# Hybrid mixer layers, then modulated latent and sliding-window attention blocks

A Trainium2 kernel in raw Bass, and a series of changes to it. Each change is traced through the code, then its result is given.

Each engine runs its own program, and hand-written semaphore counts order them. The sync engine streams weight panels into a ring of four SBUF buffers, and the tensor engine frees each slot by raising `panels_used`. A norm passes through the scalar engine's squares, a tensor-engine sum in `bank[7]`, a square root with `eps` and the vector engine's reciprocal into `rstd`. Feed-forward tiles alternate between two PSUM and SBUF slots: the scalar engine evacuates or activates them, and the vector engine writes products into `ff`. Dependent vector instructions pass through `link`, which counts `dve_step`, or wait on a named semaphore.

## The inputs

The reference program's inputs, by name, type and shape:

~~~text
x: float32 [1, 256, 1024]
attn_norm_w: float32 [2, 1024]
w_in: float32 [2, 1024, 2964]
ssd_conv_w: float32 [2, 4, 1024]
ssd_conv_b: float32 [2, 1024]
ssd_dt_bias: float32 [2, 8]
ssd_a_log: float32 [2, 8]
ssd_d: float32 [2, 8]
ssd_norm_w: float32 [2, 512]
sc_conv_w: float32 [2, 3, 256]
cmp_k_pos: float32 [2, 32, 64]
cmp_k_w1: float32 [2, 2048, 128]
cmp_k_w2: float32 [2, 128, 64]
cmp_v_pos: float32 [2, 32, 64]
cmp_v_w1: float32 [2, 2048, 128]
cmp_v_w2: float32 [2, 128, 64]
w_out: float32 [2, 1024, 1024]
ffn_norm_w: float32 [2, 1024]
ffn_w_up: float32 [2, 1024, 5504]
ffn_conv_w: float32 [2, 3, 5504]
ffn_conv_b: float32 [2, 5504]
ffn_w_down: float32 [2, 2752, 1024]
final_norm_w: float32 [1024]
c_2: float32 [1, 1024]
ctx_2: float32 [1, 256, 1024]
c_ctx_2: float32 [1024]
mod_w_2: float32 [2, 1024, 9216]
mod_b_2: float32 [2, 9216]
norm_g_2: float32 [2, 3, 1024]
final_norm_g_2: float32 [1024]
ffn_w_in_2: float32 [2, 2, 1024, 5632]
ffn_w_out_2: float32 [2, 2, 2816, 1024]
mla_w_down_2: float32 [1, 1024, 832]
mla_q_norm_2: float32 [1, 512]
mla_kv_norm_2: float32 [1, 256]
mla_w_uq_2: float32 [1, 512, 1536]
mla_w_ukv_2: float32 [1, 256, 2048]
mla_w_o_2: float32 [1, 1024, 1024]
swa_w_qkv_2: float32 [1, 1024, 1536]
swa_sink_2: float32 [1, 16]
swa_w_o_2: float32 [1, 1024, 1024]
na_w_qkv_2: float32 [0, 1024, 3072]
na_rpb_2: float32 [0, 16, 15, 31]
na_w_o_2: float32 [0, 1024, 1024]
diff_w_qkv_2: float32 [0, 1024, 3072]
diff_lambda_2: float32 [0, 4, 64]
diff_norm_g_2: float32 [0, 128]
diff_w_o_2: float32 [0, 1024, 1024]
~~~

## The kernel

This version passes the check below. Parts that the changes do not touch are left out, as marked.

~~~python
from contextlib import ExitStack
import concourse.bass as bass
import numpy as np
from concourse import mybir
F32 = mybir.dt.float32
ALU = mybir.AluOpType
ACT = mybir.ActivationFunctionType
AXX = mybir.AxisListType.X
P = 128
DM = 1024
KD = DM // P
T = 256
EPS = 1e-6
NEG = -1e30
LAYERS = 2
HEADS, HDIM, GROUPS, STATE = 8, 64, 2, 128
INNER = HEADS * HDIM
XBC = INNER + 2 * GROUPS * STATE
SC = 256
FF1, FF1_TILES = 2752, 22
CMP_BLOCK, CMP_STRIDE, N_CMP = 32, 16, 15
TM = HEADS + 64 + 64 + 12
U_KCVC, U_KS, U_KW, U_Q, U_SCB, U_SCC, U_SCH, U_XBC, U_Z, U_TILES = 0, 1, 2, 3, 5, 7, 9, 11, 19, 23
PAD = 3
UW = PAD + T
FF2_TILES = 22
N_MOD = 9
MLA_HEADS, SWA_HEADS, SWA_KV = 8, 16, 4
RING = 4
PANEL = 3072
MODW = 384
MOD_PANELS = LAYERS * N_MOD * DM // MODW
STREAM = [("mod", MOD_PANELS, KD * MODW)]
for _l in range(LAYERS):
    STREAM += [(f"l{_l}_in0", 1, KD * (P + TM)), (f"l{_l}_in", 11, 2 * KD * P), (f"l{_l}_cmp", 2, 16 * P),
               (f"l{_l}_out", 4, 2 * KD * P), (f"l{_l}_up", FF1_TILES, 2 * KD * P), (f"l{_l}_down", KD, FF1_TILES * P)]
STREAM += [("m0_upa", FF2_TILES, 2 * KD * P), ("m0_downa", KD, FF2_TILES * P),
           ("mla_down", 4, 2 * KD * P), ("mla_pair", 4, 2560), ("mla_o", 4, 2 * KD * P),
           ("m0_upb", FF2_TILES, 2 * KD * P), ("m0_downb", KD, FF2_TILES * P),
           ("m1_upa", FF2_TILES, 2 * KD * P), ("m1_downa", KD, FF2_TILES * P),
           ("swa_qkv", 7, 2 * KD * P), ("swa_o", 4, 2 * KD * P),
           ("m1_upb", FF2_TILES, 2 * KD * P), ("m1_downb", KD, FF2_TILES * P)]
FIRST_PANEL, _at = {}, 0
for _name, _count, _ in STREAM:
    FIRST_PANEL[_name] = _at
    _at += _count
def table(widths):
    out, at = {}, 0
    for name, w in widths:
        out[name] = (at, w)
        at += w
    return out, at
PARAMS, PARAM_W = table(
    [(f"{n}{l}", w) for l in range(LAYERS) for n, w in (
        ("attn_norm", KD), ("ffn_norm", KD), ("conv_w", 32), ("conv_b", 8), ("dt_bias", HEADS), ("a_log", HEADS),
        ("d_skip", 4), ("ssd_norm", 4), ("sc_w", 6), ("pos", CMP_BLOCK), ("k_w2", P), ("v_w2", 64),
        ("ffn_conv", FF1_TILES * 8))]
    + [("final1", KD), ("cond", KD * 2), ("mod_norm", LAYERS * 3 * KD), ("mod_b", LAYERS * N_MOD * KD),
       ("final2", KD), ("q_norm", 4), ("kv_norm", 2), ("sink", SWA_HEADS)])
CONSTS, CONST_W = table([("ident", P), ("tri", 2 * T), ("rot", P), ("cos1", T), ("sin1", T), ("cos2", T), ("sin2", T),
                         ("causal", 2 * T), ("decay_mask", 384), ("cmp_add", 32), ("cmp_keep", 32),
                         ("window", 2 * T), ("head_pick", HEADS * P)])
class Tally:
    def __init__(self):
        self.at = {}
    def take(self, name, n):
        base = self.at.get(name, 0)
        self.at[name] = base + n
        return base
class Chain:
    def __init__(self, eng, sem):
        self.eng, self.sem, self.n, self.extra = eng, sem, 0, 0
    def __call__(self, ins):
        self.n += 1
        ins.then_inc(self.sem, 1)
        self.eng.wait_ge(self.sem, self.extra + self.n)
def turns(eng, count, unroll, body, chain=None, links=0, peel=0):
    full = count // unroll
    for n in range(peel * unroll):
        body(n, n % unroll, n // unroll)
    at = chain.n if chain else 0
    with eng.Fori(peel, full) as i:
        if chain:
            chain.extra = (i - peel) * (links * unroll) if peel else i * (links * unroll)
        for j in range(unroll):
            body(i * unroll + j, j, i)
    if chain:
        assert chain.n - at == links * unroll
        chain.n, chain.extra = at + links * unroll * (full - peel), 0
    for n in range(full * unroll, count):
        body(n, n % unroll, n // unroll)
def two_blocks(nc, xT, ctxT, params_d, consts_d, weights, out_d):
    ctx = ExitStack()
    with ctx:
        def sb(name, shape):
            return ctx.enter_context(nc.sbuf_tensor("sb_" + name, shape, F32))
        sems = {}
        def S(name):
            if name not in sems:
                sems[name] = ctx.enter_context(nc.semaphore(name))
            return sems[name]
        ring = [sb(f"ring{s}", [P, PANEL]) for s in range(RING)]
        res = sb("res", [P, KD, 2 * T])
        h = sb("h", [P, KD, 2 * T])
        mid = sb("mid", [P, 22 * 512])
        params = sb("params", [P, PARAM_W])
        consts = sb("consts", [P, CONST_W])
        modT = sb("modT", [P, LAYERS * N_MOD * KD, 2])
        cond = sb("cond", [P, KD * 2])
        mod_row = sb("mod_row", [2, 2, MODW])
        sq = sb("sq", [P, 2, 2 * T])
        eps = sb("eps", [P, 1])
        root_warm = sb("root_warm", [P, 1])
        rms_of = sb("rms_of", [P, 2 * T])
        rstd = sb("rstd", [P, 2 * T])
        inv = {n: sb(f"inv{n}", [P, P]) for n in (1024, 512, 256)}
        ucv = sb("ucv", [P, 2, 2, 2 + T])
        cva = sb("cva", [P, 2, T])
        sil = sb("sil", [P, 2, 2 * T])
        sbS = sb("sbS", [P, 2, 512])
        sbP = sb("sbP", [P, 2, 512])
        sbPT = sb("sbPT", [P, 2, 512])
        sbPC = sb("sbPC", [P, 2, 16])
# ... lines 124 to 137 left out
        bank = [ctx.enter_context(nc.psum_tensor(f"bank{b}", [P, 512], F32)) for b in range(8)]
        def par(name, a=0, b=None):
            at, w = PARAMS[name]
            return params[:, at + a:at + (w if b is None else b)]
        def con(name, a=0, b=None):
            at, w = CONSTS[name]
            return consts[:, at + a:at + (w if b is None else b)]
        def region(at, *shape):
            n = int(np.prod(shape))
            v = mid[:, at:at + n]
            return (v.rearrange("p (a b) -> p a b", a=shape[0]) if len(shape) == 2 else v), at + n
        ident = con("ident")
        ff = mid[:, :].rearrange("p (n t) -> p n t", n=22)
        U, at = region(0, U_TILES, UW)
# ... lines 152 to 170 left out
        def mod(l, c, k, s):
            q = (l * N_MOD + c) * KD + k
            return modT[:, q, s:s + 1]
        def streams(n):
            return [(s, s * T) for s in range(n // T)]
        block = ctx.enter_context(nc.Block())
        @block.sync
        def _(sp):
            sp.dma_start(params[:, :], params_d).then_inc(S("params_in"), 16)
            sp.dma_start(consts[:, :], consts_d).then_inc(S("consts_in"), 16)
            sp.dma_start(res[:, :, 0:T], xT).then_inc(S("x_in"), 16)
            sp.dma_start(res[:, :, T:2 * T], ctxT).then_inc(S("ctx_in"), 16)
            sp.sem_inc(S("panels_used"), RING)
            for name, count, width in STREAM:
                g0 = FIRST_PANEL[name]
                def load(n, j, i):
                    sp.wait_ge(S("panels_used"), n + (g0 + 1))
                    slot = (g0 + j) % RING
                    sp.dma_start(ring[slot][:, 0:width], weights[name][n]).then_inc(S(f"landed{slot}"), 16)
                if count >= 2 * RING:
                    turns(sp, count, RING, load)
                else:
                    for n in range(count):
                        load(n, n % RING, n // RING)
            sp.wait_ge(S("final_out"), KD)
            sp.dma_start(out_d, h[:, :, 0:T]).then_inc(S("stored"), 16)
            sp.wait_ge(S("stored"), 16)
        @block.gpsimd
        def _(pool):
            for n in inv:
                nc.gpsimd.memset(inv[n][:, :], 1.0 / n).then_inc(S("fills"), 1)
            nc.gpsimd.memset(eps[:, :], EPS).then_inc(S("fills"), 1)
            nc.gpsimd.memset(ucv[:, :, :, 0:2], 0.0).then_inc(S("fills"), 1)
        @block.tensor
        def _(pe):
            tally = Tally()
            take = tally.take
            def mm(out, lhsT, rhs, start, stop):
                return nc.tensor.matmul(out, lhsT, rhs, start=start, stop=stop, skip_group_check=True)
            def panel(name, n, j, i):
                g = FIRST_PANEL[name] + j
                pe.wait_ge(S(f"landed{g % RING}"), i * 16 + (g // RING + 1) * 16)
                return ring[g % RING]
            def panel_at(name, n):
                return panel(name, n, n % RING, n // RING)
            def norm(K, N, const):
                b = take("norm_sq", K)
                c = take("rms_done", 1)
                if c:
                    pe.wait_ge(S("rms_done"), c)
                for k in range(K):
                    pe.wait_ge(S("norm_sq"), b + k + 1)
                    last = mm(bank[7][:, 0:N], inv[const][:, :], sq[:, k % 2, 0:N], k == 0, k == K - 1)
                    last.then_inc(S("norm_sum"), 1)
            pe.wait_ge(S("cond_ready"), 1)
            pe.wait_ge(S("consts_in"), 16)
            def mod_cols(n, j):
                pe.wait_ge(S("mod_row"), n + 1)
                pe.wait_ge(S("mod_vec"), n + 1)
                for t in range(3):
                    last = mm(bank[2 + j % 2][:, 2 * t:2 * t + 2], mod_row[0:2, j % 2, t * P:(t + 1) * P],
                              ident[0:2, 0:2], True, True)
                last.then_inc(S("mod_cols"), 1)
            pe.sem_inc(S("mod_vec"), 2)
            def mod_panel(n, j, i):
                w = panel("mod", n, j, i)
                if not (isinstance(n, int) and n < 2):
                    pe.wait_ge(S("mod_row"), n - 1)
                for k in range(KD):
                    last = mm(bank[j % 2][0:2, 0:MODW], cond[:, 2 * k:2 * k + 2], w[:, k * MODW:(k + 1) * MODW],
                              k == 0, k == KD - 1)
                last.then_inc(S("panels_used"), 1)
                if not (isinstance(n, int) and n == 0):
                    mod_cols(n - 1, (j - 1) % RING)
            turns(pe, MOD_PANELS, RING, mod_panel, peel=1)
            mod_cols(MOD_PANELS - 1, (MOD_PANELS - 1) % 2)
            def project(name, N, K=KD):
                b = take("res_done", KD)
                for n in range(KD // 2):
                    w = panel_at(name, n)
                    for t in range(2):
                        m = 2 * n + t
                        if m >= 2:
                            pe.wait_ge(S("res_done"), b + m - 1)
                        for k in range(K):
                            last = mm(bank[4 + t][:, 0:N], w[:, (t * K + k) * P:(t * K + k + 1) * P],
                                      h[:, k, 0:N], k == 0, k == K - 1)
                        last.then_inc(S("panels_used" if t else "half_panel"), 1)
            def down(name, N):
                b = take("res_done", KD)
                for_first = b
                def tile(n, j, i):
                    w = panel(name, n, j, i)
                    if not (isinstance(n, int) and n < 2):
                        pe.wait_ge(S("res_done"), n + (for_first - 1))
                    for k in range(22):
                        last = mm(bank[4 + j % 2][:, 0:N], w[:, k * P:(k + 1) * P], ff[:, k, 0:N], k == 0, k == 21)
                    last.then_inc(S("panels_used"), 1)
                turns(pe, KD, RING, tile, peel=1)
            def ffn1(name):
                b = take("up_evac", FF1_TILES)
                hb = take("norm_h", KD)
                pe.wait_ge(S("norm_h"), hb + KD)
                def tile(n, j, i):
                    w = panel(name + "_up", n, j, i)
                    if not (isinstance(n, int) and n < 2):
                        pe.wait_ge(S("up_evac"), n + (b - 1))
                    for half in range(2):
                        for k in range(KD):
                            last = mm(bank[j % 2][:, half * T:(half + 1) * T],
                                      w[:, (half * KD + k) * P:(half * KD + k + 1) * P], h[:, k, 0:T],
                                      k == 0, k == KD - 1)
                    last.then_inc(S("panels_used"), 1)
                turns(pe, FF1_TILES, RING, tile, peel=1)
                m = take("ff_mid", FF1_TILES)
                pe.wait_ge(S("ff_mid"), m + FF1_TILES)
                down(name + "_down", T)
            def ffn2(up, dn, N):
                hb = take("norm_shifted", KD * (N // T))
                pe.wait_ge(S("norm_shifted"), hb + KD * (N // T))
                m = take("ff_mid", FF2_TILES)
                def tile(n, j, i):
                    w = panel(up, n, j, i)
                    if not (isinstance(n, int) and n < 2):
                        pe.wait_ge(S("ff_mid"), n + (m - 1))
                    for half in range(2):
                        for k in range(KD):
                            last = mm(bank[2 * (j % 2) + half][:, 0:N],
                                      w[:, (half * KD + k) * P:(half * KD + k + 1) * P], h[:, k, 0:N],
                                      k == 0, k == KD - 1)
                    last.then_inc(S("panels_used"), 1)
                turns(pe, FF2_TILES, RING, tile, peel=1)
                pe.wait_ge(S("ff_mid"), m + FF2_TILES)
                down(dn, N)
            def attention(units, scores, flips, products, shared=False):
# ... lines 306 to 323 left out
            def mixers(l):
                L = f"l{l}"
# ... lines 326 to 360 left out
                mm(bank[5][0:HEADS, T:2 * T], a[:, 0, :], tri[:, 0, :], True, False)
                mm(bank[5][0:HEADS, T:2 * T], a[:, 1, :], tri[:, 1, :], False, True).then_inc(S("cumulated"), 1)
                tk = take("tpos_ready", 1)
                pe.wait_ge(S("tpos_ready"), tk + 1)
# ... lines 365 to 375 left out
                mm(bank[6][:, 0:N_CMP], par(f"k_w2{l}"), hid[:, 0, :], True, True)
                mm(bank[6][0:N_CMP, 64:128], hid[:, 1, :], par(f"v_w2{l}"), True, True).then_inc(S("cmp_kv"), 1)
                x = take("xbc_ready", 8)
                pe.wait_ge(S("xbc_ready"), x + 8)
# ... lines 380 to 384 left out
                for g in range(GROUPS):
                    B, C = xc[:, 4 + g, :], xc[:, 6 + g, :]
# ... lines 387 to 391 left out
                def where(u):
                    hh, b = u // 2, u % 2
                    return slice(64 * (hh % 2), 64 * (hh % 2) + 64), hh, b
# ... lines 395 to 406 left out
                def products(u):
# ... lines 408 to 413 left out
                    return last
                ahead, turn, product = attention(8, scores, flips, products, shared=True)
                ahead(0)
                for u in range(9):
# ... lines 418 to 427 left out
                def spread(hh):
                    if hh >= 2:
                        pe.wait_ge(S("ssd_diff"), y + hh - 1)
                    mm(bank[hh % 2][:, 0:T], con("head_pick", hh * P, (hh + 1) * P)[0:HEADS, :], acsT[:, :],
                       True, True).then_inc(S("ssd_spread"), 1)
                spread(0)
                spread(1)
                for hh in range(HEADS):
# ... lines 436 to 438 left out
                    o = bank[2 + t % 2]
                    if hh % 2 == 0 and t >= 2:
                        pe.wait_ge(S("ssd_out"), yo + t - 1)
                    mm(o[rows, 0:T], xdt[:, 0, hh * 64:(hh + 1) * 64], sbP[:, hh % 2, 0:T], True, False)
                    mm(o[rows, P:T], xdt[:, 1, hh * 64:(hh + 1) * 64], sbP[:, hh % 2, T:384], False,
                       True).then_inc(S("ssd_y"), 1)
                    if hh + 2 < HEADS:
                        spread(hh + 2)
                norm(4, T, 512)
                m = take("mixed", 6)
                pe.wait_ge(S("mixed"), m + 6)
                project(L + "_out", T)
            pe.wait_ge(S("fills"), 5)
            for l in range(LAYERS):
                mixers(l)
                norm(KD, T, 1024)
                ffn1(f"l{l}")
            norm(KD, T, 1024)
            norm(KD, 2 * T, 1024)
            ffn2("m0_upa", "m0_downa", 2 * T)
            norm(KD, 2 * T, 1024)
            hb = take("norm_shifted", 2 * KD)
# ... lines 461 to 471 left out
            pe.wait_ge(S("lat_evac"), d + 4)
            mm(bank[4][:, 0:T], con("rot"), dpj[:, 6, 0:T], True, True).then_inc(S("rotated"), 1)
            norm(4, 2 * T, 512)
            norm(2, 2 * T, 256)
            pe.wait_ge(S("lat_normed"), 6)
            def pair_tiles(p):
                w = panel_at("mla_pair", p)
# ... lines 479 to 501 left out
            def pair_rot(p):
                qn, qr, qrot, kn, vv = pairs[p % 2]
                pe.wait_ge(S("pair_evac"), 7 * p + 6)
                mm(bank[3][:, 0:T], con("rot"), qr[:, 0:T], True, True).then_inc(S("pair_rot"), 1)
            def mla_scores(u):
                p, hh, b = u // 8, u // 4 % 2, u % 4
# ... lines 508 to 512 left out
                A = bank[u % 2]
# ... lines 514 to 519 left out
            def mla_flips(u):
                for c in range(4 if u % 4 < 2 else 2):
                    last = nc.tensor.transpose(bank[4 + u % 2][:, c * P:(c + 1) * P],
                                               sbP[:, u % 2, c * P:(c + 1) * P], ident)
                return last
# ... lines 525 to 590 left out
            def swa_scores(u):
                hh, b = u // 2, u % 2
                rows, q = slice(64 * (hh % 2), 64 * (hh % 2) + 64), slice(b * P, (b + 1) * P)
                A = bank[u % 2]
                mm(A[:, 0:T], sq_qrot[rows, hh // 2, q], sq_k[rows, hh // 4, 0:T], True, True)
                return mm(A[:, T:2 * T], sq_q[rows, hh // 2, q], sq_k[rows, hh // 4, T:2 * T], True, True)
            def swa_flips(u):
                for c in range(4):
                    last = nc.tensor.transpose(bank[4 + u % 2][:, c * P:(c + 1) * P],
                                               sbP[:, u % 2, c * P:(c + 1) * P], ident)
                return last
            def swa_products(u):
# ... lines 603 to 624 left out
        def _(act):
            take = Tally().take
            panels = FIRST_PANEL
            def run(out, in_, func, **kw):
                return nc.scalar.activation(out, in_, func, **kw)
            def panel_done(name, n):
                act.wait_ge(S("panels_used"), n + (panels[name] + RING + 1))
            def squares(K, src, N, ready=None):
                b = take("norm_sum", K)
                run(root_warm[:, :], eps[:, :], ACT.Sqrt)
                for k in range(K):
                    if ready:
                        ready(k)
                    if b + k >= 2:
                        act.wait_ge(S("norm_sum"), b + k - 1)
                    run(sq[:, k % 2, 0:N], src(k), ACT.Square).then_inc(S("norm_sq"), 1)
                act.wait_ge(S("norm_sum"), b + K)
                c = take("rms_done", 1)
                if c:
                    act.wait_ge(S("rstd_ready"), c)
                run(rms_of[:, 0:N], bank[7][:, 0:N], ACT.Sqrt, bias=eps[:, :]).then_inc(S("rms_done"), 1)
            def res_tile(N):
                b = take("res_done", KD)
                return lambda k: act.wait_ge(S("res_done"), b + k + 1)
            def res_norm(N, ready):
                squares(KD, lambda k: res[:, k, 0:N], N, ready)
            def shifts(l, c, N):
                b = take("norm_scaled", KD * (N // T))
                n = 0
                for k in range(KD):
                    for s, at in streams(N):
                        n += 1
                        act.wait_ge(S("norm_scaled"), b + n)
                        run(h[:, k, at:at + T], h[:, k, at:at + T], ACT.Identity,
                            bias=mod(l, c, k, s)).then_inc(S("norm_shifted"), 1)
            def ffn1(name):
                b = take("ff_mid", FF1_TILES)
                g = take("gate_ready", FF1_TILES)
                u = take("up_evac", FF1_TILES)
                def tile(n, j, i):
                    panel_done(name + "_up", n)
                    if not (isinstance(n, int) and n < 2):
                        act.wait_ge(S("ff_mid"), n + (b - 1))
                    run(ucv[:, j % 2, :, 2:2 + T], bank[j % 2][:, :].rearrange("p (a t) -> p a t", a=2),
                        ACT.Copy).then_inc(S("up_evac"), 1)
                    act.wait_ge(S("gate_ready"), n + (g + 1))
                    run(sil[:, j % 2, 0:T], cva[:, 0, :], ACT.Silu).then_inc(S("gate_act"), 1)
                turns(act, FF1_TILES, 2, tile, peel=1)
            def ffn2(name, N):
                b = take("ff_mid", FF2_TILES)
                def tile(n, j, i):
                    panel_done(name, n)
                    if not (isinstance(n, int) and n < 2):
                        act.wait_ge(S("ff_mid"), n + (b - 1))
                    run(sil[:, j % 2, 0:N], bank[2 * (j % 2)][:, 0:N], ACT.Silu).then_inc(S("gate_act"), 1)
                turns(act, FF2_TILES, 2, tile, peel=1)
            def mixers(l, ready):
                L = f"l{l}"
                res_norm(T, ready)
                panel_done(L + "_in0", 0)
                run(U[:, U_KCVC, PAD:UW], bank[6][:, 0:T], ACT.Copy).then_inc(S("in_evac"), 1)
                for tb in range(2):
                    last = run(tm[:, tb, :], bank[2 + tb][:, 0:TM], ACT.Copy)
                last.then_inc(S("in_evac"), 1)
                def pair(n, j, i):
                    panel_done(L + "_in", n)
                    run(U[:, bass.ds(n * 2 + 1, 2), PAD:UW], bank[j % 2][:, :].rearrange("p (a t) -> p a t", a=2),
                        ACT.Copy).then_inc(S("in_evac"), 1)
                e = take("in_evac", 13)
                turns(act, 11, 2, pair)
                act.wait_ge(S("in_evac"), e + 13)
                x = take("dt_raw", 1)
                act.wait_ge(S("dt_raw"), x + 1)
                run(dtw[:, 1, :], dtw[:, 0, :], ACT.Exp, scale=-1.0).then_inc(S("dt_exp"), 1)
                run(gate[:, :, :], tm[:, :, 136:148], ACT.Exp, scale=-1.0).then_inc(S("dt_exp"), 1)
                run(ea[:, :], par(f"a_log{l}"), ACT.Exp).then_inc(S("dt_exp"), 1)
                x = take("xbc_conv", 8)
                for t in range(8):
                    act.wait_ge(S("xbc_conv"), x + t + 1)
                    run(xc[:, t, :], xc[:, t, :], ACT.Silu).then_inc(S("xbc_ready"), 1)
                run(U[:, U_Z:U_Z + 4, PAD:UW], U[:, U_Z:U_Z + 4, PAD:UW], ACT.Silu).then_inc(S("z_ready"), 1)
                panel_done(L + "_cmp", 1)
                for r in range(2):
                    run(hid[:, r, :], bank[6 + r][:, 0:N_CMP], ACT.Gelu_apprx_tanh).then_inc(S("hid_ready"), 1)
                b = take("att", 8)
                def exps(u):
                    act.wait_ge(S("att_max"), b + u + 1)
                    if u >= 2:
                        act.wait_ge(S("att_flips"), b + u - 1)
                    for r in range(2):
                        run(sbP[:, u % 2, r * T:(r + 1) * T], sbS[:, u % 2, r * T:(r + 1) * T], ACT.Exp,
                            bias=stat[:, u % 2, 3 + r:4 + r], scale=0.125, accum_out=stat[:, u % 2, 6 + r:7 + r])
                    run(sbPC[:, u % 2, 0:N_CMP], sbPC[:, u % 2, 0:N_CMP], ACT.Exp,
                        bias=stat[:, u % 2, 5:6], scale=0.125).then_inc(S("att_exp"), 1)
                def copies(u):
                    act.wait_ge(S("att_flips"), b + u + 1)
                    if u >= 2:
                        act.wait_ge(S("att_prod"), b + u - 1)
                    run(sbPCT[0:N_CMP, u % 2, :], bank[2 + u % 2][0:N_CMP, P:2 * P], ACT.Copy)
                    run(sbPT[:, u % 2, :], bank[4 + u % 2][:, :], ACT.Copy).then_inc(S("att_turned"), 1)
                exps(0)
                for u in range(8):
                    if u < 7:
                        exps(u + 1)
                    copies(u)
                y = take("ssd", HEADS)
                for hh in range(HEADS):
                    act.wait_ge(S("ssd_diff"), y + hh + 1)
                    if hh >= 2:
                        act.wait_ge(S("ssd_y"), y + hh - 1)
                    run(sbP[:, hh % 2, 0:384], sbS[:, hh % 2, 0:384], ACT.Exp).then_inc(S("ssd_exp"), 1)
                o = take("ssd_out", 4)
                squares(4, lambda k: yss[:, k, :], T, lambda k: act.wait_ge(S("ssd_out"), o + k + 1))
            act.wait_ge(S("fills"), 5)
            act.wait_ge(S("params_in"), 16)
            run(cond[:, :], par("cond"), ACT.Silu).then_inc(S("cond_ready"), 1)
            def mod_row_copy(n, j, i):
                panel_done("mod", n)
                if not (isinstance(n, int) and n < 2):
                    act.wait_ge(S("mod_cols"), n - 1)
                run(mod_row[0:2, j % 2, :], bank[j % 2][0:2, 0:MODW], ACT.Copy).then_inc(S("mod_row"), 1)
            turns(act, MOD_PANELS, 2, mod_row_copy, peel=1)
            act.wait_ge(S("x_in"), 16)
            ready = None
            for l in range(LAYERS):
                mixers(l, ready)
                res_norm(T, res_tile(T))
# ... lines 752 to 781 left out
            def attention(b, units, width, scores_at, scale, between=None):
                def exps(u):
# ... lines 784 to 786 left out
                    W = width(u)
                    run(sbP[:, u % 2, 0:W], scores_at(u)[:, 0:W], ACT.Exp, bias=stat[:, u % 2, 1:2], scale=scale,
                        accum_out=stat[:, u % 2, 2:3]).then_inc(S("att_exp"), 1)
                def copies(u):
# ... lines 791 to 793 left out
                    W = width(u)
# ... lines 795 to 826 left out
            def swa_exps(u):
                act.wait_ge(S("att_max"), b + u + 1)
                if u >= 2:
                    act.wait_ge(S("att_flips"), b + u - 1)
                run(sbP[:, u % 2, :], sbS[:, u % 2, :], ACT.Exp, bias=stat[:, u % 2, 1:2], scale=0.125,
                    accum_out=stat[:, u % 2, 2:3])
                run(stat[:, u % 2, 3:4], par("sink", u // 2, u // 2 + 1), ACT.Exp,
                    bias=stat[:, u % 2, 1:2]).then_inc(S("att_exp"), 1)
            def swa_copies(u):
                act.wait_ge(S("att_flips"), b + u + 1)
                if u >= 2:
                    act.wait_ge(S("att_prod"), b + u - 1)
                run(sbPT[:, u % 2, :], bank[4 + u % 2][:, :], ACT.Copy).then_inc(S("att_turned"), 1)
# ... lines 840 to 847 left out
            res_norm(T, res_tile(T))
        @block.vector
        def _(dve):
            take = Tally().take
            link = Chain(dve, S("dve_step"))
            V = nc.vector
            def panel_done(name, n):
                dve.wait_ge(S("panels_used"), n + (FIRST_PANEL[name] + RING + 1))
            def rms(K, N):
                c = take("rms_done", 1)
                dve.wait_ge(S("rms_done"), c + 1)
                V.reciprocal(rstd[:, 0:N], rms_of[:, 0:N]).then_inc(S("rstd_ready"), 1)
                dve.wait_ge(S("rstd_ready"), c + 1)
            def normed(K, N, src, dst, gain, sem):
                rms(K, N)
                for k in range(K):
                    V.scalar_tensor_tensor(dst(k), src(k), gain(k), rstd[:, 0:N], ALU.mult,
                                           ALU.mult).then_inc(S(sem), 1)
            def norm_mod(l, c, N):
                rms(KD, N)
                for k in range(KD):
                    for s, at in streams(N):
                        V.scalar_tensor_tensor(h[:, k, at:at + T], res[:, k, at:at + T], mod(l, c + 1, k, s),
                                               rstd[:, at:at + T], ALU.mult, ALU.mult).then_inc(S("norm_scaled"), 1)
            def residual_plain(k, src):
                return V.tensor_tensor(res[:, k, 0:T], src, res[:, k, 0:T], ALU.add)
            def residual_mod(k, b, l, c, N):
                for s, at in streams(N):
                    last = V.scalar_tensor_tensor(res[:, k, at:at + T], bank[b][:, at:at + T], mod(l, c, k, s),
                                                  res[:, k, at:at + T], ALU.mult, ALU.add)
                return last
            def project(name, N, l=None, c=None):
                hp = take("half_panel", KD // 2)
                for k in range(KD):
                    if k % 2 == 0:
                        dve.wait_ge(S("half_panel"), hp + k // 2 + 1)
                    else:
                        panel_done(name, k // 2)
                    ins = residual_plain(k, bank[4 + k % 2][:, 0:N]) if c is None else residual_mod(k, 4 + k % 2, l, c, N)
                    ins.then_inc(S("res_done"), 1)
            def down(name, N, l=None, c=None):
                def tile(n, j, i):
                    panel_done(name, n)
                    b = 4 + j % 2
                    if c is None:
                        r = res[:, bass.ds(n, 1), 0:T]
                        V.tensor_tensor(r, bank[b][:, 0:T].unsqueeze(1), r, ALU.add).then_inc(S("res_done"), 1)
                        return
                    for s, at in streams(N):
                        r = res[:, bass.ds(n, 1), at:at + T]
                        g = modT[:, bass.ds(n + (l * N_MOD + c) * KD, 1), s]
                        last = V.scalar_tensor_tensor(r, bank[b][:, at:at + T].unsqueeze(1), g, r, ALU.mult, ALU.add)
                    last.then_inc(S("res_done"), 1)
                turns(dve, KD, 2, tile)
            def ffn1(l):
                name = f"l{l}"
                ub = take("up_evac", FF1_TILES)
                ga = take("gate_act", FF1_TILES)
                mb = take("ff_mid", FF1_TILES)
                w0 = PARAMS[f"ffn_conv{l}"][0]
                def tile(n, j, i):
                    dve.wait_ge(S("up_evac"), n + (ub + 1))
                    if not (isinstance(n, int) and n == 0):
                        dve.wait_ge(S("ff_mid"), n + mb)
                    for half in (1, 0):
                        u = ucv[:, j % 2, half, :]
                        c = cva[:, half, :]
                        def w(x):
                            return params[:, bass.ds(n * 8 + (w0 + 4 * half + x), 1)]
                        link(V.tensor_scalar(c, u[:, 2:2 + T], w(2), w(3), ALU.mult, ALU.add))
                        link(V.scalar_tensor_tensor(c, u[:, 1:1 + T], w(1), c, ALU.mult, ALU.add))
                        ins = V.scalar_tensor_tensor(c, u[:, 0:T], w(0), c, ALU.mult, ALU.add)
                        if half:
                            link(ins)
                        else:
                            ins.then_inc(S("gate_ready"), 1)
                    dve.wait_ge(S("gate_act"), n + (ga + 1))
                    V.tensor_tensor(ff[:, bass.ds(n, 1), 0:T], sil[:, j % 2, 0:T].unsqueeze(1),
                                    cva[:, 1, :].unsqueeze(1), ALU.mult).then_inc(S("ff_mid"), 1)
                turns(dve, FF1_TILES, 2, tile, chain=link, links=5, peel=1)
                down(name + "_down", T)
            def ffn2(up, dn, N, l, c):
                ga = take("gate_act", FF2_TILES)
                take("ff_mid", FF2_TILES)
                def tile(n, j, i):
                    dve.wait_ge(S("gate_act"), n + (ga + 1))
                    V.tensor_tensor(ff[:, bass.ds(n, 1), 0:N], sil[:, j % 2, 0:N].unsqueeze(1),
                                    bank[2 * (j % 2) + 1][:, 0:N].unsqueeze(1), ALU.mult).then_inc(S("ff_mid"), 1)
                turns(dve, FF2_TILES, 2, tile)
                down(dn, N, l, c)
            def rope(out, x, rot, cos, sin, n, sem):
                r = ropet[:, 0, 0:n * T].rearrange("p (a t) -> p a t", a=n)
                c = cos.unsqueeze(1).to_broadcast([P, n, T]) if n > 1 else cos.unsqueeze(1)
                s = sin.unsqueeze(1).to_broadcast([P, n, T]) if n > 1 else sin.unsqueeze(1)
                link(V.tensor_tensor(r, rot, s, ALU.mult))
                x2 = ropet[:, 1, 0:n * T].rearrange("p (a t) -> p a t", a=n)
                link(V.tensor_tensor(x2, x, c, ALU.mult))
                V.tensor_tensor(out, r, x2, ALU.add).then_inc(S(sem), 1)
                dve.wait_ge(S(sem), take(sem, 1) + 1)
            def mixers(l):
                normed(KD, T, lambda k: res[:, k, 0:T], lambda k: h[:, k, 0:T],
                       lambda k: par(f"attn_norm{l}", k, k + 1), "norm_h")
                e = take("in_evac", 13)
                dve.wait_ge(S("in_evac"), e + 1)
                link(V.memset(U[:, U_SCC:U_Z, 0:PAD], 0.0))
                dve.wait_ge(S("in_evac"), e + 2)
                x = dtw[:, 2, :]
                b2 = par(f"dt_bias{l}").unsqueeze(1).to_broadcast([P, 2, HEADS])
# ... lines 956 to 971 left out
                link(V.tensor_scalar(z, ex, 2.0, None, ALU.add))
                link(V.reciprocal(z, z))
                link(V.tensor_tensor(z, z, ex, ALU.mult))
                link(V.tensor_tensor(z2, z, z, ALU.mult))
# ... lines 976 to 1089 left out
                def mats(hh):
                    dve.wait_ge(S("ssd_exp"), y + hh + 1)
                    V.tensor_tensor(sbP[:, hh % 2, 0:384], sbP[:, hh % 2, 0:384], cbT[:, hh // 4, :],
                                    ALU.mult).then_inc(S("ssd_mat"), 1)
# ... lines 1094 to 1109 left out
                for k in range(4):
                    V.scalar_tensor_tensor(yT[:, k, :], yss[:, k, :], par(f"ssd_norm{l}", k, k + 1), rstd[:, 0:T],
                                           ALU.mult, ALU.mult).then_inc(S("mixed"), 1)
                project(f"l{l}_out", T)
            dve.wait_ge(S("params_in"), 16)
            dve.wait_ge(S("consts_in"), 16)
            mb = PARAMS["mod_b"][0]
            def mod_vec(n, j, i):
                dve.wait_ge(S("mod_cols"), n + 1)
                V.tensor_tensor(modT[:, bass.ds(n * 3, 3), :], bank[2 + j % 2][:, 0:6].rearrange("p (q s) -> p q s", s=2),
                                params[:, bass.ds(n * 3 + mb, 3)].unsqueeze(2).to_broadcast([P, 3, 2]),
                                ALU.add).then_inc(S("mod_vec"), 1)
            turns(dve, MOD_PANELS, 2, mod_vec)
            dve.wait_ge(S("mod_vec"), MOD_PANELS + 2)
            for l in range(LAYERS):
                for j in range(3):
                    q = (l * N_MOD + 3 * j + 1) * KD
# ... lines 1127 to 1132 left out
            dve.wait_ge(S("ctx_in"), 16)
            for l in range(LAYERS):
                mixers(l)
                normed(KD, T, lambda k: res[:, k, 0:T], lambda k: h[:, k, 0:T],
                       lambda k: par(f"ffn_norm{l}", k, k + 1), "norm_h")
                ffn1(l)
            normed(KD, T, lambda k: res[:, k, 0:T], lambda k: res[:, k, 0:T], lambda k: par("final1", k, k + 1), "final1")
            norm_mod(0, 0, 2 * T)
            ffn2("m0_upa", "m0_downa", 2 * T, 0, 2)
            norm_mod(0, 3, 2 * T)
            dve.wait_ge(S("rotated"), LAYERS + 1)
            rope(dpj[:, 6:7, 0:T], dpj[:, 6:7, 0:T], bank[4][:, 0:T].unsqueeze(1), con("cos2"), con("sin2"), 1, "key_rope")
            normed(4, 2 * T, lambda k: dpj[:, k, :], lambda k: dpj[:, k, :], lambda k: par("q_norm", k, k + 1), "lat_normed")
            dve.wait_ge(S("lat_normed"), 4)
            normed(2, 2 * T, lambda k: dpj[:, 4 + k, :], lambda k: dpj[:, 4 + k, :],
                   lambda k: par("kv_norm", k, k + 1), "lat_normed")
            def pair_rope(p):
                qn, qr, qrot, kn, vv = pairs[p % 2]
                dve.wait_ge(S("pair_rot"), p + 1)
                rope(qrot.unsqueeze(1), qr[:, 0:T].unsqueeze(1), bank[3][:, 0:T].unsqueeze(1), con("cos2"), con("sin2"),
                     1, "pair_rope")
            def attention(units, maxes, total, outs, width, between=None):
                b = take("att", units)
                def probs(u):
                    dve.wait_ge(S("att_exp"), b + u + 1)
                    W, q = width(u), u % 2
                    link(V.reciprocal(stat[:, q, 4:5], total(u)))
                    V.tensor_scalar(sbP[:, q, 0:W], sbP[:, q, 0:W], stat[:, q, 4:5], None,
                                    ALU.mult).then_inc(S("att_probs"), 1)
# ... lines 1162 to 1171 left out
            def mla_max(u, b):
                dve.wait_ge(S("att_scores"), b + u + 1)
                q = u % 2
                link(V.tensor_reduce(stat[:, q, 0:1], bank[q][:, 0:512 if u % 4 < 2 else 256], AXX, ALU.max))
                V.tensor_scalar(stat[:, q, 1:2], stat[:, q, 0:1], -(192 ** -0.5), None, ALU.mult).then_inc(S("att_max"), 1)
            def mla_out(u, b):
                dve.wait_ge(S("att_prod"), b + u + 1)
                V.tensor_copy(h[:, u // 4, (u % 4) * P:(u % 4 + 1) * P], bank[6 + u % 2][:, 0:P]).then_inc(S("att_out"), 1)
            pair_rope(0)
            attention(32, mla_max, lambda u: stat[:, u % 2, 2:3], mla_out, lambda u: 512 if u % 4 < 2 else 256,
                      lambda u: pair_rope(u // 8 + 1) if u % 8 == 3 and u // 8 < 3 else None)
            project("mla_o", 2 * T, 0, 5)
            norm_mod(0, 6, 2 * T)
# ... lines 1185 to 1208 left out
            def swa_total(u):
                s = stat[:, u % 2, :]
                link(V.tensor_tensor(s[:, 7:8], s[:, 2:3], s[:, 3:4], ALU.add))
                return s[:, 7:8]
            def swa_out(u, b):
                dve.wait_ge(S("att_prod"), b + u + 1)
                hh = u // 2
                rows = slice(64 * (hh % 2), 64 * (hh % 2) + 64)
                V.tensor_copy(h[rows, hh // 2, (u % 2) * P:(u % 2 + 1) * P], bank[6 + u % 2][rows, 0:P]).then_inc(S("att_out"), 1)
# ... lines 1218 to 1222 left out
def tiles_of(w):
    K, M = w.shape
# ... lines 1225 to 1228 left out
def pair_panels(t):
    if len(t) % 2:
        t = np.concatenate([t, np.zeros_like(t[:1])])
    n, p, k, m = t.shape
    return t.reshape(n // 2, 2, p, k, m).transpose(0, 2, 1, 3, 4).reshape(n // 2, p, 2 * k * m)
# ... lines 1234 to 1239 left out
def constants():
    c = np.zeros((P, CONST_W), np.float32)
    def put(name, v):
        at, w = CONSTS[name]
        v = np.asarray(v, np.float32)
        c[:v.shape[0], at:at + w] = v.reshape(v.shape[0], -1)
# ... lines 1246 to 1257 left out
    for name, ang in (("1", ang1), ("2", ang2)):
        ang = ang.astype(f32).T
        put("cos" + name, np.tile(np.cos(ang), (4, 1)))
# ... lines 1261 to 1271 left out
def kernel(**inputs):
# ... lines 1273 to 1276 left out
    def put(name, v):
        at, w = PARAMS[name]
        par[:v.shape[0], at:at + w] = v.reshape(v.shape[0], -1)
    def rows(v):
        return np.broadcast_to(v, (P,) + v.shape)
# ... lines 1282 to 1346 left out
    def tokens(x):
        return np.ascontiguousarray(x.reshape(T, KD, P).transpose(2, 1, 0))
# ... lines 1349 to 1353 left out
    t = {n: nc.dram_tensor(n, v.shape, F32, kind="ExternalInput").ap() for n, v in arrays.items()}
    out = nc.dram_tensor("out", (P, KD, T), F32, kind="ExternalOutput").ap()
# ... lines 1356 to 1360 left out
~~~

## The check

Each version is built for the chip and then run in the instruction-level simulator with its race detector on. The run must end, and the outputs must be finite and agree with the reference within bounds. A version can fail by a data race (a PSUM bank conflict among them), a semaphore race, a deadlock, NaN or inf, wrong values, a read of memory that it has not written, or a refusal by the build. The simulator fills memory that was never written with NaN and refuses most reads of bytes that still belong to an earlier tile.

## Change 1, to the kernel above

~~~diff
--- before.py
+++ after.py
@@ -60,6 +60,7 @@
 CONSTS, CONST_W = table([("ident", P), ("tri", 2 * T), ("rot", P), ("cos1", T), ("sin1", T), ("cos2", T), ("sin2", T),
                          ("causal", 2 * T), ("decay_mask", 384), ("cmp_add", 32), ("cmp_keep", 32),
                          ("window", 2 * T), ("head_pick", HEADS * P)])
+NORM_TOKENS = [T] * (3 * LAYERS + 1) + [2 * T] * 7 + [T] * 2
 class Tally:
     def __init__(self):
         self.at = {}
@@ -631,7 +632,6 @@
                 act.wait_ge(S("panels_used"), n + (panels[name] + RING + 1))
             def squares(K, src, N, ready=None):
                 b = take("norm_sum", K)
-                run(root_warm[:, :], eps[:, :], ACT.Sqrt)
                 for k in range(K):
                     if ready:
                         ready(k)
@@ -735,7 +735,6 @@
                     run(sbP[:, hh % 2, 0:384], sbS[:, hh % 2, 0:384], ACT.Exp).then_inc(S("ssd_exp"), 1)
                 o = take("ssd_out", 4)
                 squares(4, lambda k: yss[:, k, :], T, lambda k: act.wait_ge(S("ssd_out"), o + k + 1))
-            act.wait_ge(S("fills"), 5)
             act.wait_ge(S("params_in"), 16)
             run(cond[:, :], par("cond"), ACT.Silu).then_inc(S("cond_ready"), 1)
             def mod_row_copy(n, j, i):
~~~

The change drops the early `ACT.Sqrt` into `root_warm` from `squares` and the scalar engine's wait on `fills`, and defines a list `NORM_TOKENS` that nothing yet uses. Two things are to be checked: whether the remaining `ACT.Sqrt` reads `eps` only after its memset has completed, and whether the zeros in `ucv[:, :, :, 0:2]` have landed before the vector engine reads them.

With the early activation gone, the scalar engine's printed use of `eps` is `run(rms_of[:, 0:N], bank[7][:, 0:N], ACT.Sqrt, bias=eps[:, :])`, behind `act.wait_ge(S("norm_sum"), b + K)`. The tensor engine's `norm` raises `norm_sum`, and it is called from `mixers` and after, all behind `pe.wait_ge(S("fills"), 5)`. GpSimd raises `fills` once per memset: three for `inv`, one for `eps`, one for `ucv`. Five is the whole total, so the `eps` memset precedes the square root by way of `fills`, the tensor engine and `norm_sum`.

The vector engine's `ffn1` reads columns 0 and 1 of `ucv` through `u[:, 1:1 + T]` and `u[:, 0:T]`, after `dve.wait_ge(S("up_evac"), n + (ub + 1))`. The scalar engine raises `up_evac` with copies into columns `2:2 + T`, disjoint from the zeros. It issues them after the `norm_sum` wait in the same layer's `res_norm`, which already implies `fills` at 5. The `cond` activation reads only `params`, which has its own wait, and `NORM_TOKENS` emits no instruction.

Verdict: it passes the check.

Result: the version passed the check.

## Change 2, on top of change 1

~~~diff
--- before.py
+++ after.py
@@ -110,9 +110,8 @@
         cond = sb("cond", [P, KD * 2])
         mod_row = sb("mod_row", [2, 2, MODW])
         sq = sb("sq", [P, 2, 2 * T])
-        eps = sb("eps", [P, 1])
-        root_warm = sb("root_warm", [P, 1])
-        rms_of = sb("rms_of", [P, 2 * T])
+        mean = sb("mean", [P, 2 * T])
+        expo = sb("expo", [P, 2 * T])
         rstd = sb("rstd", [P, 2 * T])
         inv = {n: sb(f"inv{n}", [P, P]) for n in (1024, 512, 256)}
         ucv = sb("ucv", [P, 2, 2, 2 + T])
@@ -200,8 +199,12 @@
         def _(pool):
             for n in inv:
                 nc.gpsimd.memset(inv[n][:, :], 1.0 / n).then_inc(S("fills"), 1)
-            nc.gpsimd.memset(eps[:, :], EPS).then_inc(S("fills"), 1)
+            nc.gpsimd.memset(expo[:, :], -0.5).then_inc(S("fills"), 1)
             nc.gpsimd.memset(ucv[:, :, :, 0:2], 0.0).then_inc(S("fills"), 1)
+            pool.wait_ge(S("fills"), 5)
+            for n, N in enumerate(NORM_TOKENS):
+                pool.wait_ge(S("mean_ready"), n + 1)
+                nc.gpsimd.tensor_tensor(rstd[:, 0:N], mean[:, 0:N], expo[:, 0:N], ALU.pow).then_inc(S("rms_done"), 1)
         @block.tensor
         def _(pe):
             tally = Tally()
@@ -216,9 +219,9 @@
                 return panel(name, n, n % RING, n // RING)
             def norm(K, N, const):
                 b = take("norm_sq", K)
-                c = take("rms_done", 1)
+                c = take("mean_ready", 1)
                 if c:
-                    pe.wait_ge(S("rms_done"), c)
+                    pe.wait_ge(S("mean_ready"), c)
                 for k in range(K):
                     pe.wait_ge(S("norm_sq"), b + k + 1)
                     last = mm(bank[7][:, 0:N], inv[const][:, :], sq[:, k % 2, 0:N], k == 0, k == K - 1)
@@ -229,8 +232,8 @@
                 pe.wait_ge(S("mod_row"), n + 1)
                 pe.wait_ge(S("mod_vec"), n + 1)
                 for t in range(3):
-                    last = mm(bank[2 + j % 2][:, 2 * t:2 * t + 2], mod_row[0:2, j % 2, t * P:(t + 1) * P],
-                              ident[0:2, 0:2], True, True)
+                    last = nc.tensor.transpose(bank[2 + j % 2][:, 2 * t:2 * t + 2],
+                                               mod_row[0:2, j % 2, t * P:(t + 1) * P], ident[0:2, 0:2])
                 last.then_inc(S("mod_cols"), 1)
             pe.sem_inc(S("mod_vec"), 2)
             def mod_panel(n, j, i):
@@ -638,11 +641,6 @@
                     if b + k >= 2:
                         act.wait_ge(S("norm_sum"), b + k - 1)
                     run(sq[:, k % 2, 0:N], src(k), ACT.Square).then_inc(S("norm_sq"), 1)
-                act.wait_ge(S("norm_sum"), b + K)
-                c = take("rms_done", 1)
-                if c:
-                    act.wait_ge(S("rstd_ready"), c)
-                run(rms_of[:, 0:N], bank[7][:, 0:N], ACT.Sqrt, bias=eps[:, :]).then_inc(S("rms_done"), 1)
             def res_tile(N):
                 b = take("res_done", KD)
                 return lambda k: act.wait_ge(S("res_done"), b + k + 1)
@@ -853,10 +851,11 @@
             def panel_done(name, n):
                 dve.wait_ge(S("panels_used"), n + (FIRST_PANEL[name] + RING + 1))
             def rms(K, N):
+                b = take("norm_sum", K)
+                dve.wait_ge(S("norm_sum"), b + K)
                 c = take("rms_done", 1)
+                V.tensor_scalar(mean[:, 0:N], bank[7][:, 0:N], EPS, None, ALU.add).then_inc(S("mean_ready"), 1)
                 dve.wait_ge(S("rms_done"), c + 1)
-                V.reciprocal(rstd[:, 0:N], rms_of[:, 0:N]).then_inc(S("rstd_ready"), 1)
-                dve.wait_ge(S("rstd_ready"), c + 1)
             def normed(K, N, src, dst, gain, sem):
                 rms(K, N)
                 for k in range(K):
@@ -902,12 +901,9 @@
                 name = f"l{l}"
                 ub = take("up_evac", FF1_TILES)
                 ga = take("gate_act", FF1_TILES)
-                mb = take("ff_mid", FF1_TILES)
                 w0 = PARAMS[f"ffn_conv{l}"][0]
                 def tile(n, j, i):
                     dve.wait_ge(S("up_evac"), n + (ub + 1))
-                    if not (isinstance(n, int) and n == 0):
-                        dve.wait_ge(S("ff_mid"), n + mb)
                     for half in (1, 0):
                         u = ucv[:, j % 2, half, :]
                         c = cva[:, half, :]
@@ -923,11 +919,10 @@
                     dve.wait_ge(S("gate_act"), n + (ga + 1))
                     V.tensor_tensor(ff[:, bass.ds(n, 1), 0:T], sil[:, j % 2, 0:T].unsqueeze(1),
                                     cva[:, 1, :].unsqueeze(1), ALU.mult).then_inc(S("ff_mid"), 1)
-                turns(dve, FF1_TILES, 2, tile, chain=link, links=5, peel=1)
+                turns(dve, FF1_TILES, 2, tile, chain=link, links=5)
                 down(name + "_down", T)
             def ffn2(up, dn, N, l, c):
                 ga = take("gate_act", FF2_TILES)
-                take("ff_mid", FF2_TILES)
                 def tile(n, j, i):
                     dve.wait_ge(S("gate_act"), n + (ga + 1))
                     V.tensor_tensor(ff[:, bass.ds(n, 1), 0:N], sil[:, j % 2, 0:N].unsqueeze(1),
@@ -942,7 +937,6 @@
                 x2 = ropet[:, 1, 0:n * T].rearrange("p (a t) -> p a t", a=n)
                 link(V.tensor_tensor(x2, x, c, ALU.mult))
                 V.tensor_tensor(out, r, x2, ALU.add).then_inc(S(sem), 1)
-                dve.wait_ge(S(sem), take(sem, 1) + 1)
             def mixers(l):
                 normed(KD, T, lambda k: res[:, k, 0:T], lambda k: h[:, k, 0:T],
                        lambda k: par(f"attn_norm{l}", k, k + 1), "norm_h")
@@ -1142,7 +1136,6 @@
             dve.wait_ge(S("rotated"), LAYERS + 1)
             rope(dpj[:, 6:7, 0:T], dpj[:, 6:7, 0:T], bank[4][:, 0:T].unsqueeze(1), con("cos2"), con("sin2"), 1, "key_rope")
             normed(4, 2 * T, lambda k: dpj[:, k, :], lambda k: dpj[:, k, :], lambda k: par("q_norm", k, k + 1), "lat_normed")
-            dve.wait_ge(S("lat_normed"), 4)
             normed(2, 2 * T, lambda k: dpj[:, 4 + k, :], lambda k: dpj[:, 4 + k, :],
                    lambda k: par("kv_norm", k, k + 1), "lat_normed")
             def pair_rope(p):
~~~

The change moves `rstd` to a GpSimd `pow`, transposes the modulation columns, and drops the vector engine's waits on `ff_mid`, after `rope` and on `lat_normed`, with the peel of its `ffn1` loop. Two things are to be checked: whether `cva[:, 1, :]` is rewritten only after the preceding `ff` product has read it, and whether accesses following `rope` are ordered after its last add.

In `ffn1`'s `tile`, half 1 comes first, and its `V.tensor_scalar(c, ...)` rewrites `cva[:, 1, :]`. The last reader is the previous tile's product into `ff`, which raises only `ff_mid`. Each tile's five `link` steps precede its product, and its `gate_act` wait reaches back to half 0's third step. What remains before the rewrite is `up_evac` for tile n. The scalar engine makes that copy without an `ff_mid` wait for n below 2, and otherwise waits for `n + (b - 1)`, which covers products through tile n − 2. Product n − 1 is covered by no wait before the rewrite: a race on `cva`. The Trainium skill's VectorE page says the drain between Vector operations is no data fence. No page shows a chip corrupting this write after read; the rule broken is the detector's.

`rope` no longer waits for its last add, so a call directly behind another would rewrite `ropet` unordered. After the `key_rope` call, `rms` waits for `rms_done`, which follows a later vector instruction. The printed `rope` calls come after both layers' `ffn1`, so `cva` breaks before them.

Verdict: it fails with a data race.

Result: the version failed with a data race.

~~~text
RaceCondition: Single-core race (core 0)
WRITE(sb_cva) without proper synchronization with prior op READ(sb_cva) which is DVE instruction #348, but this WRITE is only synchronized with DVE instructions through #347.
Prior Instruction I-8399 : DVE TensorTensor out=[dt.float32@sb_mid_set:R[DVE_tmp_8404][[11264, 128], [1, 256]]] in=[dt.float32@sb_sil_set:[[1024, 128], [1, 256]], dt.float32@sb_cva_set+256:[[512, 128], [1, 256]]] op=AluOpType.mult  update:S[ff_mid]++1
[cut]
~~~

## Change 3, to the kernel above

~~~diff
--- before.py
+++ after.py
@@ -448,7 +448,7 @@
                 m = take("mixed", 6)
                 pe.wait_ge(S("mixed"), m + 6)
                 project(L + "_out", T)
-            pe.wait_ge(S("fills"), 5)
+            pe.wait_ge(S("fills"), 4)
             for l in range(LAYERS):
                 mixers(l)
                 norm(KD, T, 1024)
@@ -631,7 +631,6 @@
                 act.wait_ge(S("panels_used"), n + (panels[name] + RING + 1))
             def squares(K, src, N, ready=None):
                 b = take("norm_sum", K)
-                run(root_warm[:, :], eps[:, :], ACT.Sqrt)
                 for k in range(K):
                     if ready:
                         ready(k)
~~~

The change lowers the tensor engine's wait on `fills` from 5 to 4 and removes the early `ACT.Sqrt` into `root_warm`. Two things are to be checked: whether the memset of `ucv[:, :, :, 0:2]` is ordered before the vector engine reads those columns, and whether `fills` at 4 guarantees that every `inv` buffer is complete before the tensor engine reads it.

The scalar engine keeps `act.wait_ge(S("fills"), 5)` ahead of `run(cond[:, :], par("cond"), ACT.Silu)`. GpSimd issues five memsets with one increment each, so that wait covers the last of them, into `ucv[:, :, :, 0:2]`. The vector engine reads those columns in `ffn1` after `dve.wait_ge(S("up_evac"), n + (ub + 1))`. The scalar engine raises `up_evac` with copies it issues after its own wait at 5, so the zeros are in place before the reads.

In the printed lines the tensor engine reads `inv` only in `norm`. The memsets stand on the GpSimd queue as three for `inv`, one for `eps` and one for `ucv`. Before any of its work the tensor engine executes `pe.wait_ge(S("cond_ready"), 1)`, and `cond_ready` is raised by the `cond` activation that follows the scalar engine's wait at 5. All three `inv` buffers are therefore complete before the first `norm`, whatever the lowered wait asks. The removed activation wrote `root_warm`, which no printed line reads, and the remaining `ACT.Sqrt` reads `eps` behind the same wait at 5.

Verdict: it passes the check.

Result: the version passed the check.

## Change 4, on top of change 1

~~~diff
--- before.py
+++ after.py
@@ -110,9 +110,8 @@
         cond = sb("cond", [P, KD * 2])
         mod_row = sb("mod_row", [2, 2, MODW])
         sq = sb("sq", [P, 2, 2 * T])
-        eps = sb("eps", [P, 1])
-        root_warm = sb("root_warm", [P, 1])
-        rms_of = sb("rms_of", [P, 2 * T])
+        mean = sb("mean", [P, 2 * T])
+        expo = sb("expo", [P, 2 * T])
         rstd = sb("rstd", [P, 2 * T])
         inv = {n: sb(f"inv{n}", [P, P]) for n in (1024, 512, 256)}
         ucv = sb("ucv", [P, 2, 2, 2 + T])
@@ -200,8 +199,12 @@
         def _(pool):
             for n in inv:
                 nc.gpsimd.memset(inv[n][:, :], 1.0 / n).then_inc(S("fills"), 1)
-            nc.gpsimd.memset(eps[:, :], EPS).then_inc(S("fills"), 1)
+            nc.gpsimd.memset(expo[:, :], -0.5).then_inc(S("fills"), 1)
             nc.gpsimd.memset(ucv[:, :, :, 0:2], 0.0).then_inc(S("fills"), 1)
+            pool.wait_ge(S("fills"), 5)
+            for n, N in enumerate(NORM_TOKENS):
+                pool.wait_ge(S("mean_ready"), n + 1)
+                nc.gpsimd.tensor_tensor(rstd[:, 0:N], mean[:, 0:N], expo[:, 0:N], ALU.pow).then_inc(S("rms_done"), 1)
         @block.tensor
         def _(pe):
             tally = Tally()
@@ -216,9 +219,9 @@
                 return panel(name, n, n % RING, n // RING)
             def norm(K, N, const):
                 b = take("norm_sq", K)
-                c = take("rms_done", 1)
+                c = take("mean_ready", 1)
                 if c:
-                    pe.wait_ge(S("rms_done"), c)
+                    pe.wait_ge(S("mean_ready"), c)
                 for k in range(K):
                     pe.wait_ge(S("norm_sq"), b + k + 1)
                     last = mm(bank[7][:, 0:N], inv[const][:, :], sq[:, k % 2, 0:N], k == 0, k == K - 1)
@@ -229,8 +232,8 @@
                 pe.wait_ge(S("mod_row"), n + 1)
                 pe.wait_ge(S("mod_vec"), n + 1)
                 for t in range(3):
-                    last = mm(bank[2 + j % 2][:, 2 * t:2 * t + 2], mod_row[0:2, j % 2, t * P:(t + 1) * P],
-                              ident[0:2, 0:2], True, True)
+                    last = nc.tensor.transpose(bank[2 + j % 2][:, 2 * t:2 * t + 2],
+                                               mod_row[0:2, j % 2, t * P:(t + 1) * P], ident[0:2, 0:2])
                 last.then_inc(S("mod_cols"), 1)
             pe.sem_inc(S("mod_vec"), 2)
             def mod_panel(n, j, i):
@@ -638,11 +641,6 @@
                     if b + k >= 2:
                         act.wait_ge(S("norm_sum"), b + k - 1)
                     run(sq[:, k % 2, 0:N], src(k), ACT.Square).then_inc(S("norm_sq"), 1)
-                act.wait_ge(S("norm_sum"), b + K)
-                c = take("rms_done", 1)
-                if c:
-                    act.wait_ge(S("rstd_ready"), c)
-                run(rms_of[:, 0:N], bank[7][:, 0:N], ACT.Sqrt, bias=eps[:, :]).then_inc(S("rms_done"), 1)
             def res_tile(N):
                 b = take("res_done", KD)
                 return lambda k: act.wait_ge(S("res_done"), b + k + 1)
@@ -853,10 +851,11 @@
             def panel_done(name, n):
                 dve.wait_ge(S("panels_used"), n + (FIRST_PANEL[name] + RING + 1))
             def rms(K, N):
+                b = take("norm_sum", K)
+                dve.wait_ge(S("norm_sum"), b + K)
                 c = take("rms_done", 1)
+                V.tensor_scalar(mean[:, 0:N], bank[7][:, 0:N], EPS, None, ALU.add).then_inc(S("mean_ready"), 1)
                 dve.wait_ge(S("rms_done"), c + 1)
-                V.reciprocal(rstd[:, 0:N], rms_of[:, 0:N]).then_inc(S("rstd_ready"), 1)
-                dve.wait_ge(S("rstd_ready"), c + 1)
             def normed(K, N, src, dst, gain, sem):
                 rms(K, N)
                 for k in range(K):
@@ -1142,7 +1141,6 @@
             dve.wait_ge(S("rotated"), LAYERS + 1)
             rope(dpj[:, 6:7, 0:T], dpj[:, 6:7, 0:T], bank[4][:, 0:T].unsqueeze(1), con("cos2"), con("sin2"), 1, "key_rope")
             normed(4, 2 * T, lambda k: dpj[:, k, :], lambda k: dpj[:, k, :], lambda k: par("q_norm", k, k + 1), "lat_normed")
-            dve.wait_ge(S("lat_normed"), 4)
             normed(2, 2 * T, lambda k: dpj[:, 4 + k, :], lambda k: dpj[:, 4 + k, :],
                    lambda k: par("kv_norm", k, k + 1), "lat_normed")
             def pair_rope(p):
~~~

The change computes `rstd` with a `pow` on GpSimd from a `mean` that the vector engine writes, makes the modulation columns with `nc.tensor.transpose`, and drops the vector engine's wait on `lat_normed`. Two things are to be checked: whether GpSimd overwrites `rstd` only after the preceding `normed` has read it, and whether `mean_ready` keeps the tensor engine from overwriting `bank[7]` before it is read.

GpSimd's `pow` number n, counted from 0, waits for `mean_ready` at n + 1. That count comes from the `V.tensor_scalar` in `rms`, queued behind the preceding norm's multiplications, which read `rstd`. The Trainium skill's PSUM page gives VectorE a strict FIFO queue and fires attached increments on completion, so the count follows those reads. The vector engine then waits for `rms_done` at c + 1 before it reads the new `rstd`; that wait also lets the next `rms` rewrite `mean`. No printed vector instruction writes `rstd` any longer, so the deleted `lat_normed` wait protects nothing: the two calls write `dpj` tiles 0 to 3 and 4 to 5.

The same `V.tensor_scalar` reads `bank[7]` after `norm_sum` at b + K. Before its next sums the tensor engine waits for `mean_ready` at c, the number of earlier norms, so every earlier sum has been read. `NORM_TOKENS` starts with 7 widths of `T`: three norms in each of two layers and `final1`. GpSimd waits for `fills` at 5 before it reads `expo`. Transposing against `ident[0:2, 0:2]` gives the same columns.

Verdict: it passes the check.

Result: the version passed the check.

## Change 5, on top of change 4

~~~diff
--- before.py
+++ after.py
@@ -901,7 +901,6 @@
                 name = f"l{l}"
                 ub = take("up_evac", FF1_TILES)
                 ga = take("gate_act", FF1_TILES)
-                mb = take("ff_mid", FF1_TILES)
                 w0 = PARAMS[f"ffn_conv{l}"][0]
                 def tile(n, j, i):
                     dve.wait_ge(S("up_evac"), n + (ub + 1))
~~~

The change deletes the line `mb = take("ff_mid", FF1_TILES)` from the vector engine's `ffn1` and leaves the rest of that function as it was. Two things are to be checked: whether the `mb` in `dve.wait_ge(S("ff_mid"), n + mb)` equals the `ff_mid` count before that call, and whether `cva` is rewritten only after the previous tile's product has read it.

`ffn1` no longer assigns `mb`, so the name inside `tile` resolves to the enclosing `mb = PARAMS["mod_b"][0]`, set before the layer loop. One layer's parameters take 486 columns, two take 972, and `final1`, `cond` and `mod_norm` add 8 + 16 + 48, so `mod_b` starts at column 1044. The `ff_mid` count before layer 0's call is 0. For n = 1 the wait asks for 1 + 1044. `STREAM` holds two `ffn1` and four `ffn2` up stages of 22 tiles, so all products together raise `ff_mid` to 132.

Tile 0 skips the wait and leaves `gate_ready` and `ff_mid` at 1. The vector engine parks ahead of tile 1's first write to `cva`, so tile 1 does not rewrite that buffer. The scalar engine copies tile 1, bringing `up_evac` to 2, and parks on `gate_ready` at 2. The tensor engine passes tiles 2 and 3, which need `up_evac` at 1 and 2, and parks at tile 4, which needs 3. The sync engine then runs out of `panels_used`. Only the parked vector engine raises `ff_mid`, so the circle is closed.

Verdict: it deadlocks.

Result: the version deadlocked.

~~~text
DeadlockException: Deadlock detected!
simulate(): machine quiescent with 60 timeline(s) still parked — deadlock:
  core 0 I-10806: parked on SemWait { wait: SyncWait { sync_type: semaphore, id: 104, ant_name: Some("panels_used"), wait_mode: sem_ge_reg, wait_value: None, wait_reg: Some("SP_tmp_172") }, receive_overhead_ns: 0 }
  core 0 I-1767: parked on DeviceAcquire { device: Engine { engine: PE, component: WAIT_STAGE }, role: OTHER, parts: DeviceParts { mask: 65535, mode: 0 } }
  core 0 I-1767: parked on SemWait { wait: SyncWait { sync_type: semaphore, id: 147, ant_name: Some("up_evac"), wait_mode: sem_ge_reg, wait_value: None, wait_reg: Some("PE_tmp_1764") }, receive_overhead_ns: 29 }
  core 0 I-1768: parked on DeviceAcquire { device: Engine { engine: PE, component: WAIT_STAGE }, role: OTHER, parts: DeviceParts { mask: 65535, mode: 0 } }
[cut]
~~~

## Change 6, to the kernel above

~~~diff
--- before.py
+++ after.py
@@ -1143,7 +1143,6 @@
             dve.wait_ge(S("rotated"), LAYERS + 1)
             rope(dpj[:, 6:7, 0:T], dpj[:, 6:7, 0:T], bank[4][:, 0:T].unsqueeze(1), con("cos2"), con("sin2"), 1, "key_rope")
             normed(4, 2 * T, lambda k: dpj[:, k, :], lambda k: dpj[:, k, :], lambda k: par("q_norm", k, k + 1), "lat_normed")
-            dve.wait_ge(S("lat_normed"), 4)
             normed(2, 2 * T, lambda k: dpj[:, 4 + k, :], lambda k: dpj[:, 4 + k, :],
                    lambda k: par("kv_norm", k, k + 1), "lat_normed")
             def pair_rope(p):
~~~

The change removes the vector engine's `dve.wait_ge(S("lat_normed"), 4)` between the query-latent and key-value-latent calls of `normed`. Two things are to be checked: whether the second call's `V.reciprocal` writes `rstd` only after the first call's products have read it, and whether the tensor engine's wait for `lat_normed` at 6 still covers all six normalized tiles of `dpj`.

The first call's four products read `rstd` and raise `lat_normed` to 4. The second call opens with `rms`: it waits for `rms_done` and rewrites all 512 columns of `rstd` by `V.reciprocal`. Nine norms precede the query one: three in each of two layers, `final1` and two `norm_mod`. The query reciprocal thus makes `rstd_ready` 10, and the second call waits for `rms_done` at 11. The eleventh norm's `ACT.Sqrt` into `rms_of` waits for `norm_sum` and for `rstd_ready` at 10; the tensor engine's `norm(2, 2 * T, 256)` waits for `norm_sq` and for `rms_done` at 10.

These counts reach back to the query reciprocal and not to the four products queued behind it. Their reads of `rstd` are open when the second reciprocal writes it: a race. The Trainium skill's VectorE page calls the drain between Vector operations no data fence. No page shows a chip corrupting this write after read; the detector's rule is what breaks.

`pe.wait_ge(S("lat_normed"), 6)` stands after both tensor-engine norms. The calls raise 4 + 2 = 6, so that wait still covers all six tiles.

Verdict: it fails with a data race.

Result: the version failed with a data race.

~~~text
RaceCondition: Single-core race (core 0)
WRITE(sb_rstd) without proper synchronization with prior op READ(sb_rstd) which is DVE instruction #1037, but this WRITE is only synchronized with DVE instructions through #1033.
Prior Instruction I-9427 : DVE TensorScalarPtr out=[dt.float32@sb_mid_set+1536:[[11264, 128], [1, 512]]] in=[dt.float32@sb_mid_set+1536:[[11264, 128], [1, 512]], dt.float32@sb_params_set+1199:[[1218, 128], [1, 1]], dt.float32@sb_rstd_set:[[512, 128], [1, 512]]] op0=AluOpType.mult reverse0=False op1=AluOpType.mult reverse1=False apply_transpose=False is_tensor_scalar_addr=False is_scalar_tensor_tensor=True is_tensor_tensor_scan=False negate_second_output=False  update:S[lat_normed]++1
[cut]
~~~
